# A change to a kernel

A Trainium2 kernel in raw Bass. Each change is traced through the code before it is run; then its result is given, and at the end why.

## The inputs

From the reference program:

~~~python
D_MODEL = 1024
BATCH = 1
SEQ = 256
DEPTH = 1
PLE_DIM = 256
D_FF = 2816
FFN_RES_WEIGHT = 0.5
NORM_EPS = 1e-6
Q_BLOCK = 128
MLA_HEADS = 8
MLA_NOPE = 64
MLA_ROPE = 32
MLA_QK = MLA_NOPE + MLA_ROPE
MLA_V = 64
Q_LORA = 384
KV_LORA = 256
ROPE_BASE = 10000.0
SB_HEADS = 8
SB_HEAD_DIM = 64
SB_WIDTH = SB_HEADS * SB_HEAD_DIM
MLA_WIDTH = MLA_HEADS * MLA_V
COL_CQ = Q_LORA
COL_CKV = KV_LORA
COL_KROPE = MLA_ROPE
COL_SB = 3 * SB_WIDTH
COL_GATES = 2 * D_MODEL
IN_COLS = COL_CQ + COL_CKV + COL_KROPE + COL_SB + COL_GATES
SPLITS = list(np.cumsum([COL_CQ, COL_CKV, COL_KROPE, COL_SB])[:])
DEPTH_2 = 2
N_A_LAYERS = DEPTH_2 // 2
N_B_LAYERS = DEPTH_2 - N_A_LAYERS
N_HEADS = 16
HEAD_DIM = 64
N_KV_GROUPS = 4
HEADS_PER_GROUP = N_HEADS // N_KV_GROUPS
D_FF_2 = 4 * D_MODEL
CONV_WIDTH = 3
CMP_BLOCK = 32
CMP_STRIDE = 16
SEL_BLOCK = 64
SEL_TOP_N = 16
WINDOW = 512
PHI_HIDDEN = 256
N_BUCKETS = 32
MAX_DISTANCE = 128
EPS = 1e-6
NEG_INF = -1e30
FORCED_SCORE = 1e9
def setup_inputs(seed=0):
    out = dict(first_inputs(seed))
    for name, value in second_inputs(seed + 1).items():
        if name != "x":
            out[name + "_2"] = value
    return out
def setup_inputs(seed=0):
    import zlib
    import numpy as np
    out = dict(_drawn_inputs(seed))
    spreads = {}
    factors = {'ffn1_norm': 5.319,
     'mix_norm': 4.787,
     'q_latent_norm': 8.0,
     'kv_latent_norm': 8.0,
     'q_head_norm': 8.0,
     'k_head_norm': 8.0,
     'ffn2_norm': 16.116,
     'ple_norm': 200.0,
     'kv_norm_2': 10.466,
     'cmp_pe_k_2': 200.0,
     'cmp_pe_v_2': 155.781,
     'rel_bias_2': 9.742,
     'norm_mix_2': 3.404,
     'norm_mlp_2': 8.0,
     'p': 5.334,
     'w_ple_gate': 7.445,
     'w_ple_proj': 5.198}
    for name, (base, spread) in spreads.items():
        noise = np.random.default_rng([zlib.crc32(name.encode()), seed]).standard_normal(out[name].shape)
        drawn = base * np.exp(spread * noise) if base else spread * noise
        out[name] = __import__('jax').numpy.asarray(drawn.astype(out[name].dtype))
    for name, factor in factors.items():
        out[name] = (out[name] * factor).astype(out[name].dtype)
    return out
~~~

## The kernel

This version passes the check below. Parts that the changes do not touch are left out, as marked.

~~~python
from contextlib import ExitStack
import numpy as np
import concourse.bass as bass
from concourse import mybir
F32 = mybir.dt.float32
F32R = mybir.dt.float32r
BF16 = mybir.dt.bfloat16
I32 = mybir.dt.int32
ALU = mybir.AluOpType
ACT = mybir.ActivationFunctionType
AX = mybir.AxisListType
P = 128
S = 256
D = 1024
KT = D // P
FF = 2816 // P
MF = 4096 // P // 2
EPS = 1e-6
NEG = -1e30
RING = 3
CH = 2048
HEADS, NOPE, ROPE = 8, 64, 32
QK = NOPE + ROPE
NCMP = S // 16 - 1
NVALID0 = 7
G_HEADS = 16
PAIRS = G_HEADS // 2
LINE = 384
SKEW = LINE + 1
UPDATES = 4
# ... lines 31 to 39 left out
N_CHUNKS = _at
assert N_CHUNKS % RING == 0
NSA_Q = [C[f"nsa_q{j}"] for j in range(4)]
PHI = [C["phi_k"], C["phi_k"] + 1, C["phi_v"], C["phi_v"] + 1]
NSA_Q_BANK = (3, 6, 7, 5)
PHI_BANK = (1, 4)
PLE_GATE = [C["ple_gate0"]] + [C["ple_gate"] + j for j in range(3)]
# ... lines 47 to 60 left out
N_SMALL = _at
# ... lines 62 to 68 left out
N_CONST = _at
ACC, TURN, SUMS = 0, 4, 7
HID = {"ffn1": 0, "ffn2": FF, "mlp0": 2 * FF, "mlp1": 2 * FF + MF}
UPS = {"ffn1": FF, "ffn2": FF, "mlp0": MF, "mlp1": MF}
TILES = {"ffn1": FF, "ffn2": FF, "mlp0": 2 * MF, "mlp1": 2 * MF}
# ... lines 74 to 77 left out
ENDS = {"ffn1": 0, "ffn2": KT - 1}
SLOTS = (2, 0, 1)
DOWN_BANKS = (6, 0, 1, 2, 3, 0, 1, 2)
UPD = {"ffn1": 0, "mix": 8, "ffn2": 12, "ple": 20, "mix0": 24, "mlp0": 28, "kv": 36, "mlp1": 40, "final": 48}
NORMS = ["ffn1", "mix", "c_q", "c_kv", "head", "ffn2", "ple", "mix0", "mlp0", "kv", "mlp1", "final"]
NO = {n: i for i, n in enumerate(NORMS)}
# ... lines 84 to 88 left out
DRAIN = {"latent": 0, "sb": 3, "gates": 7, "conv": 15}
def down_of(stage, i):
    return C[stage] + UPS[stage] + i // 16, i // TILES[stage], i % TILES[stage] == TILES[stage] - 1
class Steps:
    def __init__(self, eng, sem):
        self.eng, self.sem, self.n = eng, sem, 0
    def inc(self, ins):
        ins.then_inc(self.sem, 1)
        self.n = self.n + 1
    def wait(self):
        self.eng.wait_ge(self.sem, self.n)
    def done(self, ins):
        self.inc(ins)
        self.wait()
def program(nc, x_t, p_t, positions, weights, small, consts, rel_bias, bias_rows, bias_skew, out):
    with ExitStack() as ctx:
        def sb(name, shape, dt=F32):
            return ctx.enter_context(nc.sbuf_tensor(name, shape, dt))
        def sem(name):
            return ctx.enter_context(nc.semaphore(name))
        bank = ctx.enter_context(nc.psum_tensor("bank", [P, 8, 512], F32))
# ... lines 110 to 119 left out
        heads = sb("heads", [P, 16, S])
# ... lines 121 to 137 left out
        mv = sb("mv", [P, 2, 512])
# ... lines 139 to 152 left out
        setup = sem("setup")
# ... lines 154 to 164 left out
        r_head, bc_ready, normed, k_raw, kr_ready, kr_done = (
            sem("r_head"), sem("bc_ready"), sem("normed"), sem("k_raw"), sem("kr_ready"), sem("kr_done"))
        m_scores, m_max, m_exp, m_prob, m_pt, m_ptc, m_pv = (
            sem("m_scores"), sem("m_max"), sem("m_exp"), sem("m_prob"), sem("m_pt"), sem("m_ptc"), sem("m_pv"))
        s_z, s_abs, s_min, s_ln, s_l, s_e, s_x, s_a, s_pv = (
            sem("s_z"), sem("s_abs"), sem("s_min"), sem("s_ln"), sem("s_l"), sem("s_e"), sem("s_x"), sem("s_a"),
            sem("s_pv"))
        merged_done = sem("merged_done")
# ... lines 173 to 190 left out
        def col(name, i=0, n=1):
            return par[:, SM[name] + i:SM[name] + i + n]
        def cst(name, n, i=0):
            return con[:, CN[name] + i:CN[name] + i + n]
        ident = cst("ident", P)
        flat = lambda t: t[:, :, :].rearrange("p a b -> p (a b)")
        x_flat, sq_flat, y_flat = flat(x_f), flat(sq), flat(y_f)
        x_hlf = x_hl[:, :, :, :].rearrange("p a b c -> p (a b c)")
        x_hf, x_lf = x_hlf[:, 0:KT * S], x_hlf[:, KT * S:2 * KT * S]
        by_l = lambda ap: ap.rearrange("p (l n) -> p l n", l=16)
        phi_second, phi_sum = second[0:60, 0, :, :], second[0:60, 1, :, :]
        two = lambda ap: ap.rearrange("p (a b) -> p a b", a=2)
        r_two = r_sb[:, :].rearrange("p (a b) -> p a b", a=1).to_broadcast([P, 2, S])
        m_p = [x_flat[:, 384 * i:384 * i + 384] for i in range(2)]
        m_t = [x_flat[:, 768 + 384 * i:1152 + 384 * i] for i in range(2)]
        s_t1 = x_flat[:, 1536:1920]
        s_t2, s_m, s_lm = (sq_flat[:, 384 * i:384 * i + 384] for i in range(3))
        s_p = [sq_flat[:, 1152 + 384 * i:1536 + 384 * i] for i in range(2)]
        v_cmp = mv[:, 0, 0:64]
        c_stat = mv[:, 1, 160:288].rearrange("p (a q h) -> p a q h", a=4, q=2)
        k_cmp = mv[:, 1, 0:64].rearrange("p (j e n) -> p j e n", j=2, e=2)
        nsa_g = mv[:, 1, 64:160].rearrange("p (a b) -> p a b", a=2)
        cmp_hid = sv[:, 0, 0:240].rearrange("p (w k n) -> p w k n", w=2, k=2)
        phi_h = sv[0:60, 1, :].rearrange("p (w n) -> p w n", w=2)
        second_flat = second[:, :, :, :].rearrange("p a b c -> p (a b c)")
        n_far = [x_flat[:, 0:1024], x_flat[:, 1024:2048], second_flat]
        n_own = [flat(t_ab), flat(hid_f), flat(nsa_p)]
        n_stat = [stat[:, 32 * i:32 * i + 32].rearrange("p (m q e b) -> p m q e b", m=4, q=2, e=2)
                  for i in range(3)]
        c_p = y_flat[:, 0:1024].rearrange("p (q t g n) -> p q t g n", q=2, t=4, g=4)
        c_t = y_flat[:, 1024:2048]
        c_n = (NVALID0, NCMP)
        k_rs, kr_cos, kr_sin = t_ab[:, 0, :], hid_f[64:128, 0, :], hid_f[64:128, 1, :]
        q_mult, lat_sq = second[:, 0, 0, :], second[:, 0, 1, :]
        rope_keys, rope_query = rope_tab[:, 0, :], rope_tab[:, 1, :]
        z_bank = (1, 3)
        sb_q, sb_k = y_f[:, 0:4, :], y_f[:, 4:8, :]
        gate = gate_or_bias
        lat_raw = heads[:, 0:5, :]
        n_q, n_ks, n_kw, n_vs, n_vw = heads[:, 0:8, :], heads[:, 8:10, :], heads[:, 10:12, :], heads[:, 12:14, :], heads[:, 14:16, :]
        def gate_parts(s):
            both = w_hi[:, s, 0:KT * P].rearrange("p (k b n) -> p k b n", k=KT, b=2)
            return both[:, :, 0, :], both[:, :, 1, :], raw[:, s, 0:KT * 64].rearrange("p (k n) -> p k n", k=KT)
        def n_parts(k):
            t, e = k // 2, k % 2
            far, own = n_far[t % 3][:, 512 * e:512 * e + 512], n_own[t % 3][:, 256 * e:256 * e + 256]
            return far[:, 0:256], far[:, 256:512], own[:, 0:128], own[:, 128:256]
        def n_scaled(eng, t, q):
            ap, n = (n_own[t % 3], 128) if q == 0 else (n_far[t % 3], 256)
            ap = ap.rearrange("p (e b n) -> p e b n", e=2, b=2)
            fac = n_stat[t % 3][:, 3, q, :, :].rearrange("p e (b n) -> p e b n", n=1).to_broadcast([P, 2, 2, n])
            return eng.tensor_tensor(ap, ap, fac, ALU.mult)
# ... lines 243 to 248 left out
        def _(sp):
# ... lines 250 to 263 left out
            sp.wait_ge(stored, 16 * UPDATES)
        @block.gpsimd
        def _(pool):
            for n, (t, value) in enumerate(((ones[:, :], 1.0), (zeros[:, :], 0.0), (v_pad[:, :, :], 0.0),
                                            (relb[32:33, :], NEG), (rope_query[0:64, :], 1.0))):
                if n >= 1:
                    pool.wait_ge(setup, n)
                nc.gpsimd.memset(t, value).then_inc(setup, 1)
            pool.wait_ge(setup, 5)
            def low(stage):
                b = HID[stage]
                for j in range(UPS[stage]):
                    pool.wait_ge(hid_hi, b + j + 1)
                    if stage in ("ffn1", "ffn2"):
                        at, src = slice(j, j + 1), hid_f[:, 0:1, :]
                    else:
                        at, src = slice(2 * j, 2 * j + 2), hid_f[:, :, :]
                    nc.gpsimd.tensor_tensor(hidden[:, at, 1, :], src, hidden[:, at, 0, :].bitcast(F32),
                                            ALU.subtract).then_inc(hid_lo, 1)
            low("ffn1")
            pool.wait_ge(bias_ready, 1)
            pool.dma_start(bias_rows.ap(), bias_1d[:, :]).then_inc(bias_out, 16)
            pool.wait_ge(bias_out, 16)
            pool.dma_start(bass.AP(tensor=bias_skew, offset=0, ap=[[P * SKEW, G_HEADS], [SKEW, P], [1, LINE]]),
                           bass.AP(tensor=bias_rows, offset=0, ap=[[LINE, G_HEADS], [0, P], [1, LINE]])
                           ).then_inc(bias_out, 16)
            pool.wait_ge(bias_out, 32)
            pool.wait_ge(m_pv, 2 * HEADS)
            pool.dma_start(heads[:, 0:2, :], p_t).then_inc(p_in, 16)
            pool.wait_ge(p_in, 16)
            low("ffn2")
            low("mlp0")
            pool.wait_ge(chunk_used, C["mlp0"] + 2 * MF)
            toeplitz = bass.AP(tensor=bias_skew, offset=P - 1, ap=[[LINE, P], [P * SKEW, G_HEADS], [1, S]])
            pool.dma_start(gate_or_bias[:, :, :], toeplitz).then_inc(bias_in, 16)
            pool.wait_ge(bias_in, 16)
            pool.wait_ge(op_lo, PC["mix1"] + 1)
            nc.gpsimd.memset(blk_k[:, :, :, 60:64].bitcast(F32), 0.0).then_inc(setup, 1)
            nc.gpsimd.memset(blk_v[:, :, :, 60:64].bitcast(F32), 0.0).then_inc(setup, 1)
            pool.wait_ge(op_lo, PC["blk_v"] + 1)
            nc.gpsimd.memset(y_flat[:, 0:1024], 0.0).then_inc(setup, 1)
            for t in range(PAIRS - 1):
                pool.wait_ge(n_fac, t + 1)
                n_scaled(nc.gpsimd, t, 0).then_inc(n_own_done, 1)
                n_scaled(nc.gpsimd, t, 1).then_inc(n_far_done, 1)
            low("mlp1")
        @block.scalar
        def _(act):
            st = Steps(act, act_step)
            def split(c, s, turn):
                act.wait_ge(raw_landed[s], 16 * turn)
                dst, src = w_hi[:, s, :], raw[:, s, :]
                if c is not None and c == C["nsa_gate"]:
                    dst, src = gate_parts(s)[0], gate_parts(s)[2]
                nc.scalar.activation(dst, src, ACT.Copy).then_inc(hi_split, 1)
            def nxt(c):
                if c + RING < N_CHUNKS:
                    act.wait_ge(chunk_used, c + 1)
                    split(c + RING, c % RING, (c + RING) // RING + 1)
            def nxt_in(c0, j, i, step):
                c = c0 + j
                act.wait_ge(chunk_used, i * step + (c + 1))
                split(None, c % RING, i * (step // RING) + (c // RING + 2))
            def hi(dst, src, full_sem=None, full_value=None, free=None):
                if full_sem is not None:
                    act.wait_ge(full_sem, full_value)
                if free is not None:
                    act.wait_ge(chunk_used, free)
                nc.scalar.activation(dst, src, ACT.Copy).then_inc(op_hi, 1)
            def gained_hi(dst, src, name, a, b):
                for t in range(a, b):
                    ins = nc.scalar.activation(dst[:, t - a, :], src[:, t - a, :], ACT.Copy, scale=col(name, t))
                ins.then_inc(op_hi, 1)
            def rsqrt(name, rows=slice(0, P), load=True):
                if load:
                    nc.scalar.preload_act_table_set("natural_log_exp_and_others")
                act.wait_ge(ms_ready, NO[name] + 1)
                st.done(nc.scalar.activation(t_a[rows, :], t_m[rows, :], ACT.Ln))
                nc.scalar.activation(t_exp[rows, :], t_a[rows, :], ACT.Exp, scale=-0.5).then_inc(r0_ready, 1)
# ... lines 343 to 356 left out
            def square(j):
                nc.scalar.activation(sq[:, 2 * j:2 * j + 2, :], h[:, 2 * j:2 * j + 2, :],
                                     ACT.Square).then_inc(sq_ready, 1)
            def norm(name, dst, free=None, chunks=(), last_chunk=None):
                operand(name, dst, free, chunks)
                if last_chunk is not None:
                    nxt(last_chunk)
                rsqrt(name)
            def second_half(stage, n, dst, src):
                nc.scalar.activation(dst, src, ACT.Copy).then_inc(second_out, 1)
# ... lines 367 to 457 left out
            def m_front(hd):
                act.wait_ge(m_max, hd + 1)
                for q in range(2):
                    c = slice(0, 128) if q == 0 else slice(128, 384)
                    o = 4 * (hd % 2) + q
                    nc.scalar.activation(m_p[hd % 2][:, c], m_p[hd % 2][:, c], ACT.Exp, scale=q_scale[:, q, hd:hd + 1],
                                         bias=stat[:, 8 + o:9 + o], accum_out=stat[:, 16 + o:17 + o]).then_inc(m_exp, 1)
            for hd in range(HEADS + 1):
                if hd < HEADS:
                    act.wait_ge(s_z, hd + 1)
                    if hd >= 1:
                        act.wait_ge(s_l, hd)
                    nc.scalar.activation(s_t1, bank[:, z_bank[hd % 2], 0:384], ACT.Abs).then_inc(s_abs, 1)
                    act.wait_ge(s_abs, hd + 1)
                    st.done(nc.scalar.activation(s_t1, s_t1, ACT.Exp, scale=-1.0))
                    nc.scalar.activation(s_t2, s_t1, ACT.Ln, bias=1.0).then_inc(s_ln, 1)
                    m_front(hd)
                if hd >= 1:
                    act.wait_ge(s_x, hd)
                    nc.scalar.activation(s_p[(hd - 1) % 2], s_p[(hd - 1) % 2], ACT.Exp).then_inc(s_a, 1)
                    act.wait_ge(m_pt, hd)
# ... lines 479 to 516 left out
            def conv_turn(i):
                nxt_in(c0, 0, i, 3)
                nxt_in(c0, 1, i, 3)
                act.wait_ge(conv_full, i + 1)
                nc.scalar.activation(y_h[:, bass.ds(i * 2, 2), :], y_f[:, bass.ds(i * 2, 2), :], ACT.Copy).then_inc(op_hi, 1)
                nxt_in(c0, 2, i, 3)
# ... lines 523 to 546 left out
            def phi_gate(w):
                act.wait_ge(chunk_used, PHI[2 * w + 1] + 1)
                nc.scalar.activation(phi_second[:, w, :], bank[64:124, PHI_BANK[w], 0:256], ACT.Copy).then_inc(phi_low, 1)
                act.wait_ge(phi_full, w + 1)
                if w == 1:
                    act.wait_ge(phi_hid, 1)
                nc.scalar.activation(t_exp[0:60, :], phi_sum[:, w, :], ACT.Sigmoid).then_inc(phi_sig, 1)
# ... lines 554 to 560 left out
            def n_exps(k):
                act.wait_ge(n_max, k + 1)
                ns = n_stat[k // 2 % 3]
                for m, ap in enumerate(n_parts(k)):
                    q, e, b = 1 - m // 2, k % 2, m % 2
                    nc.scalar.activation(ap, ap, ACT.Exp, scale=-1.0, bias=ns[:, 1, q, e, b:b + 1],
                                         accum_out=ns[:, 2, q, e, b:b + 1]).then_inc(n_exp, 1)
            def n_copies(t):
                act.wait_ge(n_pt, 2 * t + 1)
                if t >= 2:
                    act.wait_ge(n_pv, t - 1)
                nc.scalar.activation(nsa_t[:, t % 2, 0, 0:512], bank[:, 5, :], ACT.Copy).then_inc(n_ptc, 1)
                if t % 2 == 0:
                    act.wait_ge(n_pt, 2 * t + 2)
                    nc.scalar.activation(nsa_t[:, t % 2, :, 512:768], two(bank[:, 7, :]), ACT.Copy).then_inc(n_ptx, 1)
            def v_in(w):
                act.wait_ge(chunk_used, C["v_att"] + w + 1)
                for t in range(2):
                    nc.scalar.activation((n_vs, n_vw)[w][:, t, :], bank[:, 6 + w, t * 256:t * 256 + 256], ACT.Copy,
                                         scale=r_tok[:, 0, t:t + 1]).then_inc(v_done, 1)
# ... lines 581 to 593 left out
            for t in range(2, PAIRS + 2):
# ... lines 595 to 599 left out
                if t == 2:
                    act.wait_ge(c_pt, 1)
                    nc.scalar.activation(c_t[:, 512:1024], bank[:, 1, :], ACT.Copy).then_inc(c_ptc, 1)
                if t in (5, 7, 9):
                    m = (t - 5) // 2
# ... lines 605 to 611 left out
        def _(dve):
            st = Steps(dve, dve_step)
            V = nc.vector
            def split(s, count):
                dve.wait_ge(hi_split, count)
                V.tensor_tensor(w_lo[:, s, :], raw[:, s, :], w_hi[:, s, :].bitcast(F32), ALU.subtract).then_inc(lo_split, 1)
            def nxt(c):
                if c + RING == C["nsa_gate"]:
                    g_hi, g_lo, g_raw_ = gate_parts(c % RING)
                    dve.wait_ge(hi_split, c + RING + 1)
                    V.tensor_tensor(g_lo, g_raw_, g_hi.bitcast(F32), ALU.subtract).then_inc(lo_split, 1)
                elif c + RING < N_CHUNKS:
                    split(c % RING, c + RING + 1)
            def nxt_in(c0, j, i, step):
                split((c0 + j) % RING, i * step + (c0 + j + RING + 1))
            made = [0]
            def lo(dst, src, hi_part):
                made[0] += 1
                dve.wait_ge(op_hi, made[0])
                V.tensor_tensor(dst, src, hi_part.bitcast(F32), ALU.subtract).then_inc(op_lo, 1)
            def rsqrt(name, ss, width=D, r_out=None, last=None):
                dve.wait_ge(ss_ready, NO[name] + 1)
                V.tensor_scalar(t_m[:, :], ss, 1.0 / width, EPS, ALU.mult, ALU.add).then_inc(ms_ready, 1)
                newton(name, r_out, last)
            def newton(name, r_out, last=None):
                dve.wait_ge(r0_ready, NO[name] + 1)
                st.done(V.tensor_tensor(t_a[:, :], t_exp[:, :], t_exp[:, :], ALU.mult))
                st.done(V.scalar_tensor_tensor(out=t_a[:, :], in0=t_a[:, :], scalar=-0.5, in1=t_m[:, :],
                                               op0=ALU.mult, op1=ALU.mult))
                ins = V.scalar_tensor_tensor(out=r_out, in0=t_a[:, :], scalar=1.5, in1=t_exp[:, :],
                                             op0=ALU.add, op1=ALU.mult)
                if last is None:
                    st.done(ins)
                else:
                    ins.then_inc(last, 1)
            def gained_lo(dst, src, hi_part, name, a, b):
                made[0] += 1
                dve.wait_ge(op_hi, made[0])
                for t in range(a, b):
                    ins = V.scalar_tensor_tensor(out=dst[:, t - a, :], in0=src[:, t - a, :], scalar=col(name, t),
                                                 in1=hi_part[:, t - a, :].bitcast(F32), op0=ALU.mult,
                                                 op1=ALU.subtract)
                ins.then_inc(op_lo, 1)
            def operand_piece(name, d_h, d_l, j):
                assert made[0] == PC[name] + j
                a = slice(2 * j, 2 * j + 2)
                gained_lo(d_l[:, a, :], h[:, a, :], d_h[:, a, :], name, 2 * j, 2 * j + 2)
            def sum_step(name, j):
                dve.wait_ge(sq_ready, SQ[name] + j + 1)
                st.done(V.tensor_tensor(sq[:, 0:2, :], sq[:, 0:2, :], sq[:, 2 * j:2 * j + 2, :], ALU.add))
                if j == 3:
                    V.tensor_tensor(sq[:, 0, :], sq[:, 0, :], sq[:, 1, :], ALU.add).then_inc(sum_ready, 1)
            def sum_tiles(name):
                for j in range(1, 4):
                    sum_step(name, j)
            def update_piece(scale, j):
                hj = h[:, 2 * j:2 * j + 2, :]
                V.scalar_tensor_tensor(out=hj, in0=two(bank[:, ACC + j, :]), scalar=scale, in1=hj, op0=ALU.mult,
                                       op1=ALU.add).then_inc(h_upd, 1)
            def project_out(stage, following, d_h, d_l):
                c = C[stage]
                for j in range(4):
                    dve.wait_ge(chunk_used, c + j + 1)
                    update_piece(1.0, j)
                    if j >= 1:
                        operand_piece(following, d_h, d_l, j - 1)
                    if j < 3:
                        nxt(c + j)
                operand_piece(following, d_h, d_l, 3)
                sum_tiles(following)
                nxt(c + 3)
            def factor(name, bk=SUMS):
                rsqrt(name, bank[:, bk, 0:S], r_out=r_sb[:, :])
# ... lines 685 to 753 left out
            def rope_tables():
                dve.wait_ge(rope_sin, 1)
                st.done(V.tensor_scalar(rope_keys, rope_keys, cst("sign", 1), None, ALU.mult))
                dve.wait_ge(setup, 5)
                V.tensor_copy(rope_query[64:96, :], rope_keys[64:96, :])
                st.done(V.tensor_copy(rope_query[96:128, :], rope_keys[0:32, :]))
                V.scalar_tensor_tensor(out=q_mult, in0=rope_query, scalar=col("q_head"), in1=r_lat[:, 0, :],
                                       op0=ALU.mult, op1=ALU.mult)
            def latent_squares():
                for i, rows in enumerate((slice(0, 64), slice(64, 128))):
                    ins = V.scalar_tensor_tensor(out=lat_sq[rows, :], in0=r_lat[rows, i, :], scalar=1.0 / QK,
                                                 in1=r_lat[rows, i, :], op0=ALU.mult, op1=ALU.mult)
                st.done(ins)
            def rotary_key():
                V.scalar_tensor_tensor(out=kr_cos, in0=k_rs[64:128, :], scalar=col("k_rot")[64:128],
                                       in1=rope_keys[64:128, :], op0=ALU.mult, op1=ALU.mult)
                st.done(V.scalar_tensor_tensor(out=kr_sin, in0=k_rs[0:64, :], scalar=col("k_rot")[0:64],
                                               in1=rope_keys[0:64, :], op0=ALU.mult, op1=ALU.mult))
                V.tensor_tensor(kr_cos, kr_cos, kr_sin, ALU.add).then_inc(kr_ready, 1)
# ... lines 773 to 845 left out
            def keys_in(t):
                b = two(bank[:, 4 + t, :])
                dve.wait_ge(sq_ready, SQ["head"] + t + 6)
                for e in range(2):
                    k = heads[0:NOPE, 8 + 4 * t + e:8 + 4 * t + e + 3:2, :]
                    rows = slice(64 * e, 64 * e + 64)
                    lat = r_lat[rows, 1:2, :].to_broadcast([64, 2, S])
                    V.scalar_tensor_tensor(out=k, in0=b[rows], scalar=col("k_head")[rows], in1=lat, op0=ALU.mult,
                                           op1=ALU.mult).then_inc(qk_raw, 1)
            def normed_keys(p):
                dve.wait_ge(bc_ready, p // 2 + 1)
                y = heads[:, 8 + 2 * p:10 + 2 * p, :]
                V.tensor_tensor(y, y, two(bank[:, key_bank[p], :]), ALU.mult).then_inc(normed, 1)
# ... lines 859 to 870 left out
            for t in range(2):
                V.tensor_scalar(mv[:, t, :], bank[:, 2 + t, :], r_tok[:, 1, t:t + 1], None, ALU.mult).then_inc(qk_raw, 1)
            for p in range(2, 4):
                normed_keys(p)
            def gate_raw(j):
                dve.wait_ge(chunk_used, C["gates"] + j + 1)
                V.tensor_tensor(gate[:, 2 * j:2 * j + 2, :], two(bank[:, 6 + j % 2, :]), r_two,
                                ALU.mult).then_inc(drained, 1)
            def gates_in(j):
                gate_raw(j)
                nxt(C["gates"] + j)
            dve.wait_ge(rq_done, 2)
            for hd in range(HEADS + 1):
                o = 4 * (hd % 2)
                if hd < HEADS:
                    dve.wait_ge(s_z, hd + 1)
                    dve.wait_ge(s_abs, hd + 1)
                    V.tensor_scalar(s_m, bank[:, z_bank[hd % 2], 0:384], -1.0, 0.0, ALU.mult, ALU.min).then_inc(s_min, 1)
                    dve.wait_ge(m_scores, hd + 1)
                    mp = m_p[hd % 2]
                    if hd >= 2:
# ... lines 892 to 898 left out
                    V.tensor_tensor(stat[:, 8 + o:10 + o], stat[:, o:o + 2], q_minus[:, :, hd],
                                    ALU.mult).then_inc(m_max, 1)
                if hd >= 1:
                    dve.wait_ge(s_e, hd)
                    if hd >= 3:
                        dve.wait_ge(s_pv, hd - 2)
                    V.tensor_tensor(s_p[(hd - 1) % 2], bank[:, z_bank[(hd - 1) % 2], 0:384], cst("sb_neg", 384), ALU.add).then_inc(s_x, 1)
                if hd < HEADS:
                    dve.wait_ge(s_ln, hd + 1)
# ... lines 908 to 1022 left out
            def raw_in(w):
                dve.wait_ge(chunk_used, C["kv_raw"] + w + 1)
                V.tensor_tensor(kv_f[w][:, :, :], two(bank[:, TURN + w, :]), r_two, ALU.mult).then_inc(kv_done, 1)
            def blocks(w, halves):
                dve.wait_ge(kv_done, w + 1)
                pe = col("pe_k" if w == 0 else "pe_v", 0, 16)
                for half in halves:
                    for e in range(2):
                        rows = slice(64 * half, 64 * half + 64)
                        src = kv_f[w][64 * e:64 * e + 64, :, :].rearrange("p a (n l) -> p l a n", l=16)
                        dst = y_flat[rows, 960 * w:960 * w + 960].rearrange("p (l g n) -> p l g n", l=16, g=4)
                        V.tensor_tensor(dst[:, :, e:4:2, :], src[:, :, :, half:half + NCMP],
                                        pe[rows, :].rearrange("p (l a n) -> p l a n", a=1, n=1).to_broadcast(
                                            [64, 16, 2, NCMP]), ALU.add).then_inc(blk_ready, 1)
            def keys_in(w):
                dve.wait_ge(chunk_used, C["k_att"] + w + 1)
                V.tensor_tensor((n_ks, n_kw)[w], two(bank[:, (6, 0)[w], :]), r_two, ALU.mult).then_inc(kv_done, 1)
# ... lines 1040 to 1055 left out
            def query(j):
                dve.wait_ge(chunk_used, NSA_Q[j] + 1)
                V.scalar_tensor_tensor(out=n_q[:, 2 * j:2 * j + 2, :], in0=two(bank[:, NSA_Q_BANK[j], :]),
                                       scalar=0.125, in1=r_two, op0=ALU.mult, op1=ALU.mult).then_inc(q_done, 1)
# ... lines 1060 to 1074 left out
            def phi_silu(w):
                dve.wait_ge(phi_low, w + 1)
                V.tensor_tensor(phi_sum[:, w, :], bank[0:60, PHI_BANK[w], 0:256], phi_second[:, w, :],
                                ALU.add).then_inc(phi_full, 1)
                dve.wait_ge(phi_full, w + 1)
                dve.wait_ge(phi_sig, w + 1)
                V.tensor_tensor(phi_h[:, w, :], phi_sum[:, w, :], t_exp[0:60, :], ALU.mult).then_inc(phi_hid, 1)
# ... lines 1082 to 1102 left out
            def n_factors(t):
                ns, at = n_stat[t % 3], 3 * NSA_ORDER[2 * t] + 1
                g = nsa_g[:, :, :].rearrange("p q (e x) -> p q e x", e=4)[:, :, 2 * (t // 4):2 * (t // 4) + 2,
                                                                        at % 12:at % 12 + 2]
                dve.wait_ge(n_exp, 8 * t + 8)
                V.reciprocal(ns[:, 3], ns[:, 2]).then_inc(n_rec, 1)
                dve.wait_ge(n_rec, t + 1)
                V.tensor_tensor(ns[:, 3], ns[:, 3], g, ALU.mult).then_inc(n_fac, 1)
            def n_copies(t):
                dve.wait_ge(n_pt, 2 * t + 2)
                if t >= 2:
                    dve.wait_ge(n_pv, t - 1)
                V.tensor_copy(nsa_t[:, t % 2, 1, 0:512], bank[:, 6, :]).then_inc(n_ptd, 1)
                if t % 2 == 1:
                    V.tensor_copy(nsa_t[:, t % 2, :, 512:768], two(bank[:, 7, :])).then_inc(n_ptx, 1)
            dve.wait_ge(phi_t, 1)
            V.tensor_copy(sv[:, 0, 0:240], bank[:, 0, 0:240]).then_inc(phi_hid, 1)
            query(3)
            n_tops(0)
            n_tops(1)
            dve.wait_ge(phi_mm, 1)
            for e in range(2):
                rows = slice(64 * e, 64 * e + 64)
                src = bank[rows, 0, 256:288].rearrange("p (a b) -> p a b", a=2)
                ins = V.tensor_copy(k_cmp[rows, :, e, 0:NCMP], src[:, :, 0:NCMP])
            ins.then_inc(cmp_done, 1)
            for g in range(4):
                rows = slice(32 * g, 32 * g + NCMP)
                ins = V.tensor_copy(v_cmp[rows, :], bank[rows, 0, 320:384])
            ins.then_inc(cmp_done, 1)
            nxt(NSA_Q[3])
            n_factors(0)
            c_max, c_sum, c_rec, c_fac = (c_stat[:, m, :, :] for m in range(4))
            by_head = lambda ap: ap.rearrange("p (t g) -> p t g", t=4)
            dve.wait_ge(c_scores, 1)
            dve.wait_ge(setup, 8)
            for q in range(2):
                c = c_p[:, q, :, :, 0:c_n[q]]
                first = (159, 31)[q]
                bs = gate_or_bias[:, :, first:256:16].rearrange("p (g t) n -> p t g n", g=4)
                src = bank[:, q, :].rearrange("p (t g n) -> p t g n", t=4, g=4)[:, :, :, 0:c_n[q]]
                st.done(V.tensor_tensor(c, src, bs, ALU.add))
                st.done(V.tensor_reduce(by_head(c_max[:, q, :]), c, AX.X, ALU.max))
                mx = c_max[:, q, :].rearrange("p (t g n) -> p t g n", t=4, n=1).to_broadcast([P, 4, 4, c_n[q]])
                V.tensor_tensor(c, c, mx, ALU.subtract).then_inc(c_sub, 1)
            n_tops(2)
            n_tops(3)
            dve.wait_ge(c_exp, 2)
            for q in range(2):
                c = c_p[:, q, :, :, 0:c_n[q]]
                st.done(V.tensor_reduce(by_head(c_sum[:, q, :]), c, AX.X, ALU.add))
            st.done(V.reciprocal(c_rec, c_sum))
            for q in range(2):
                g0 = nsa_g[:, q, 0:48:3].rearrange("p (g t) -> p t g", g=4)
# ... lines 1157 to 1161 left out
            for t in range(2, PAIRS + 2):
# ... lines 1163 to 1173 left out
                if t == 2:
                    dve.wait_ge(c_pt, 1)
                    V.tensor_copy(c_t[:, 0:512], bank[:, 0, :]).then_inc(c_ptc, 1)
                if t == PAIRS + 1:
                    nxt(C["v_att"] + 1)
# ... lines 1179 to 1194 left out
        def _(pe):
            mm = nc.tensor.matmul
            def product(out_, s, c, m, x, start, stop, **kw):
                mm(out_, w_hi[:, s, c:c + m], x[:, 0, :], start=start, stop=False, **kw)
                mm(out_, w_hi[:, s, c:c + m], x[:, 1, :], start=False, stop=False, **kw)
                return mm(out_, w_lo[:, s, c:c + m], x[:, 0, :], start=False, stop=stop, **kw)
            def wide(out_, s, c, m, x, start, stop):
                kw = dict(skip_group_check=True)
                mm(out_, w_hi[:, s, c:c + m], x, start=start, stop=False, **kw)
                return mm(out_[:, 0:S], w_lo[:, s, c:c + m], x[:, 0, :], start=False, stop=stop, **kw)
            def arrived(count):
                pe.wait_ge(lo_split, count)
# ... lines 1207 to 1221 left out
            def two_pairs(c, banks, x, pieces, cut, between=None):
                n = NP[pieces]
                for a, b in ((0, cut), (cut, n)):
                    for j in range(2):
# ... lines 1226 to 1235 left out
                        if b == n:
                            last.then_inc(chunk_used, 1)
                            if j == 0 and between is not None:
                                between()
            def up(s, slot, x, pieces=None, first=False):
                if pieces is None:
                    for t in range(2):
# ... lines 1243 to 1272 left out
            def sum_squares(count, bk=SUMS, tile=0):
                pe.wait_ge(sum_ready, count)
                mm(bank[:, bk, 0:S], ones[:, :], sq[:, tile, :], start=True, stop=True).then_inc(ss_ready, 1)
            def transposed_factors(c, *srcs):
                pe.wait_ge(r_ready, c)
                for n, src in enumerate(srcs):
                    for t in range(2):
                        ins = nc.tensor.transpose(bank[:, SUMS, 256 * n + P * t:256 * n + P * t + P],
                                                  src[:, P * t:P * t + P], ident)
                ins.then_inc(rt_mm, 1)
# ... lines 1283 to 1308 left out
            def project(name, banks, x, piece, waits=None):
                for j, bk in enumerate(banks):
                    c = C[name] + j
                    arrived(c + 1)
                    if waits is not None and waits[j] is not None:
                        pe.wait_ge(drained, waits[j])
                    pair(c % RING, bk, x, piece if j == 0 else None).then_inc(chunk_used, 1)
            pe.wait_ge(setup, 4)
            feed_forward("ffn1", x_hl, 1)
            project("latent", [TURN], x_hl, "mix")
# ... lines 1319 to 1321 left out
            mm(bank[0:16, 6, 0:384], relb[:, :], con[0:33, CN["bucket"]:CN["bucket"] + 384], start=True,
               stop=True).then_inc(bias_mm, 1)
            for j in range(1, 3):
                c = C["latent"] + j
# ... lines 1326 to 1353 left out
            last.then_inc(k_raw, 1)
            kw = dict(skip_group_check=True)
            for hd in range(8):
                if hd % 2 == 0:
                    pe.wait_ge(sq_ready, SQ["head"] + hd // 2 + 2)
                rows = slice(32 * (hd % 2), 32 * (hd % 2) + 32)
                mm(bank[rows, SUMS, 0:S], cst("pick", 32, 31 - hd // 2), sq[:, hd, :], start=hd < 2, stop=hd >= 6, **kw)
            pe.wait_ge(sq_ready, SQ["head"] + 7)
            for o in range(4):
                rows = slice(64 + 32 * (o % 2), 96 + 32 * (o % 2))
                mm(bank[rows, SUMS, 0:S], cst("pick_two", 32, 31 - 2 * (o // 2)), x_f[:, o, :], start=o < 2, stop=o >= 2, **kw)
            mm(bank[:, SUMS, S:2 * S], con[64:96, CN["of_keys"]:CN["of_keys"] + P], x_f[64:96, 4, :], start=True,
               stop=True, **kw).then_inc(ss_ready, 1)
            pe.wait_ge(qk_raw, 2)
            tokens(s, lambda t: bank[:, 2 + t, :], 512, (3, 4), y_hl, [512, D + 512], True,
                   True).then_inc(chunk_used, 1)
            def gate_steps(a, b):
                for n in range(a, b):
# ... lines 1372 to 1383 left out
            def key_factors(first):
                for e in range(2):
                    for p in (first, first + 1):
                        at = 64 + 32 * (p % 2)
                        one = CN["ident"] + at + 2 * (p // 2) + e
                        row = con[at:at + 32, one:one + 1].to_broadcast([32, P])
                        ins = mm(bank[:, key_bank[p], e * S:e * S + S], row, t_b[at:at + 32, :], start=True, stop=True, **kw)
                ins.then_inc(bc_ready, 1)
            gate_steps(0, 8)
            pe.wait_ge(r_head, 1)
            for t in range(2):
                ins = nc.tensor.transpose(bank[:, 0, P * t:P * t + P], t_b[:, P * t:P * t + P], ident)
            ins.then_inc(rq_mm, 1)
            pe.wait_ge(qk_raw, 8)
            key_factors(0)
            gate_steps(8, 16)
            pe.wait_ge(rq_done, 2)
            pe.wait_ge(normed, 1)
            for hd in range(HEADS + 1):
                if hd < HEADS:
                    if hd >= 1:
                        pe.wait_ge(m_max, hd)
                    if hd == 1:
                        pe.wait_ge(normed, 4)
                    q, k = heads[:, hd, :], heads[:, 8 + hd, :]
                    mm(bank[:, 0, 0:128], q[:, 0:128], k[:, 0:128], start=True, stop=True)
                    mm(bank[:, 0, 128:384], q[:, 128:256], k, start=True, stop=True).then_inc(m_scores, 1)
                    if hd >= 2:
                        pe.wait_ge(s_x, hd - 1)
                    z = bank[:, z_bank[hd % 2], :]
                    r = slice(64 * (hd % 2), 64 * (hd % 2) + 64)
                    q, k = sb_q[r, hd // 2, :], sb_k[r, hd // 2, :]
                    mm(z[:, 0:256], k[:, 0:128], q, start=True, stop=False, **kw)
                    mm(z[:, 256:384], k[:, 128:256], q[:, 128:256], start=False, stop=False, **kw).then_inc(s_z, 1)
                if hd == 0:
                    pe.wait_ge(qk_raw, 10)
                    key_factors(2)
                    gate_steps(16, 32)
                if hd >= 1:
                    g = hd - 1
                    r = slice(64 * (g % 2), 64 * (g % 2) + 64)
                    pe.wait_ge(s_l, g + 1)
                    e = bank[:, z_bank[g % 2], :]
                    mm(e[:, 0:384], cst("tri", P), s_lm, start=False, stop=False, **kw)
                    mm(e[:, 128:256], ones[:, :], s_lm[:, 256:384], start=False, stop=True, **kw).then_inc(s_e, 1)
                    pe.wait_ge(m_prob, g + 1)
                    if g >= 1:
                        pe.wait_ge(m_ptc, g)
                    mp, b2 = m_p[g % 2], bank[:, 2, :]
                    for blk in range(3):
                        ins = nc.tensor.transpose(b2[:, blk * P:blk * P + P], mp[:, blk * P:blk * P + P], ident)
                    ins.then_inc(m_pt, 1)
                    gate_steps(gate_at[g], gate_at[g + 1])
                    cols = slice(g * 64, g * 64 + 64)
                    ob = 4 + g // 2 % 2
                    pe.wait_ge(m_ptc, g + 1)
# ... lines 1440 to 1443 left out
                    os, sp_ = bank[64 - 64 * (g % 2):128 - 64 * (g % 2), ob, S:2 * S], s_p[g % 2]
                    mm(om, mv[:, 0, cols], mt[:, 0:256], start=True, stop=False, **kw)
                    mm(os, sv[:, 0, cols], sp_[:, 0:256], start=True, stop=False, **kw)
                    mm(om[:, 128:256], mv[:, 1, cols], mt[:, 256:384], start=False, stop=True, **kw).then_inc(m_pv, 2)
                    mm(os[:, 128:256], sv[:, 1, cols], sp_[:, 256:384], start=False, stop=True, **kw).then_inc(s_pv, 1)
            gate_steps(124, 128)
            for half in range(2):
# ... lines 1451 to 1497 left out
            T = nc.tensor.transpose
            kw = dict(skip_group_check=True)
            def query(j):
                c = NSA_Q[j]
                arrived(c + 1)
                pair(c % RING, NSA_Q_BANK[j], y_hl, "mix1" if j == 0 else None).then_inc(chunk_used, 1)
            def n_score(t):
# ... lines 1505 to 1507 left out
                def piece(e, o, tok, keys):
                    r = slice(64 * e, 64 * e + 64)
                    return mm(o, n_q[r, t, tok], heads[r, keys[0], keys[1]], start=True, stop=True, **kw)
                q0, q1 = slice(0, 128), slice(128, 256)
                sel, win = (8 + j, slice(0, 256)), (10 + j, slice(0, 256))
                near = (slice(8 + j, 12, 2), slice(0, 128))
                piece(0, bank[:, 4, 0:256], q0, near).then_inc(n_near, 1)
                piece(1, bank[:, 3, 0:256], q1, sel)
# ... lines 1516 to 1529 left out
                        pe.wait_ge((n_ptc, n_ptd)[e], t)
                        pe.wait_ge(n_ptx, t)
                    a, b = bank[:, 5 + e, :], bank[:, 7, 256 * e:256 * e + 256]
                    T(a[:, 0:128], s0, ident)
                    T(a[:, 128:256], s1[:, 0:128], ident)
                    T(a[:, 256:384], w0, ident)
                    T(a[:, 384:512], w1[:, 0:128], ident)
                    T(b[:, 0:128], s1[:, 128:256], ident)
                    T(b[:, 128:256], w1[:, 128:256], ident).then_inc(n_pt, 1)
            def n_out(t):
                pe.wait_ge(n_ptc, t + 1)
                pe.wait_ge(n_ptd, t + 1)
                pe.wait_ge(n_ptx, t + 1)
                if t >= 4 and t % 2 == 0:
                    pe.wait_ge(op_lo, PC["o_nsa"] + t // 2 - 1)
                for part in range(5):
                    for e in range(2):
                        grp = 2 * (t // 4) + e
                        cols, own = slice(64 * grp, 64 * grp + 64), slice(32 * grp, 32 * grp + NCMP)
                        nt = nsa_t[:, t % 2, e, :]
                        o = bank[64 * e:64 * e + 64, t // 2 % 2, (t % 2) * S:(t % 2) * S + S]
                        if part == 0:
                            mm(o, n_vs[:, 0, cols], nt[:, 0:256], start=True, stop=False, **kw)
                        elif part == 1:
                            mm(o, n_vw[:, 0, cols], nt[:, 256:512], start=False, stop=False, **kw)
                        elif part == 2:
                            mm(o, v_cmp[own, :], c_t[own, (t % 4) * S:(t % 4) * S + S], start=False, stop=False, **kw)
                        elif part == 3:
                            mm(o[:, 128:256], n_vs[:, 1, cols], nt[:, 512:640], start=False, stop=False, **kw)
                        else:
                            ins = mm(o[:, 128:256], n_vw[:, 1, cols], nt[:, 640:768], start=False, stop=True, **kw)
                ins.then_inc(n_pv, 1)
            query(0)
            c = C["nsa_gate"]
            arrived(c + 1)
            for k in range(KT):
                both = w_hi[:, c % RING, P * k:P * k + P]
                mm(bank[:, 2, 0:S], both, y_h[:, k, :], start=k == 0, stop=False)
                last = mm(bank[:, 2, 0:S], both, y_l[:, k, :], start=False, stop=k == KT - 1)
            last.then_inc(chunk_used, 1)
            pe.wait_ge(kv_done, 3)
            query(1)
            pe.wait_ge(g_raw, 1)
            for t in range(2):
                ins = T(bank[:, 5, 48 * t:48 * t + 48], t_a[0:48, P * t:P * t + P],
                        con[0:48, CN["ident"]:CN["ident"] + 48])
            ins.then_inc(g_tr, 1)
            def compress(w):
                pe.wait_ge(op_lo, PC["blk_k"] + w + 1)
                for half in range(2):
                    c = PHI[2 * w + half]
                    arrived(c + 1)
                    for l in range(8):
                        o = bank[:, PHI_BANK[w], 0:256]
                        both = (blk_k, blk_v)[w][:, 8 * half + l, :, :].rearrange("p a b -> p (a b)")
                        wh, wl = (t[:, c % RING, l * 256:l * 256 + 256] for t in (w_hi, w_lo))
                        mm(o, both, wh, start=half == 0 and l == 0, stop=False)
                        last = mm(o, both, wl, start=False, stop=half == 1 and l == 7)
                    last.then_inc(chunk_used, 1)
            pe.wait_ge(setup, 7)
            compress(0)
            query(2)
# ... lines 1592 to 1603 left out
            for g in range(4):
                e = g % 2
                for k in range(2):
                    at = 256 + (g // 2) * 16
                    mm(bank[64 * e:64 * e + 64, 0, at:at + NCMP],
                       col("phi_k2", k * 64, 64), cmp_hid[:, 0, k, g * NCMP:(g + 1) * NCMP],
                       start=k == 0, stop=k == 1, **kw)
# ... lines 1611 to 1615 left out
            def value(w):
                c = C["v_att"] + w
                arrived(c + 1)
                tokens(c % RING, lambda t: bank[:, 6 + w, t * 256:t * 256 + 256], 256, range(KT), x_hl, 0, True,
                       True).then_inc(chunk_used, 1)
            pe.wait_ge(q_done, 3)
            value(0)
# ... lines 1623 to 1655 left out
NSA_ORDER = [(2 * (t // 4) + e) * 4 + t % 4 for t in range(8) for e in range(2)]
def make_constants():
    c = np.zeros((P, N_CONST), np.float32)
    def put(name, a, row=0):
        c[row:row + a.shape[0], CN[name]:CN[name] + a.shape[1]] = a
# ... lines 1661 to 1691 left out
    def add(a):
        a = a.reshape(P, -1)
        n = -(-a.shape[1] // CH) * CH
        a = np.concatenate([a, np.zeros((P, n - a.shape[1]), np.float32)], 1)
        chunks.extend(a[:, k:k + CH] for k in range(0, n, CH))
    def rows(a, kt=None):
        return a.reshape(-1, P, a.shape[1]).transpose(1, 0, 2)
    def pairs(a):
        for n in range(0, a.shape[1], 256):
            add(rows(a[:, n:n + 256]))
    def down(w_out):
        n = w_out.shape[0] // P
        add(w_out.reshape(n, P, KT, P).transpose(1, 2, 0, 3))
    def ffn(w_in, w_out):
        n = FF * P
        for f in range(FF):
            add(rows(np.concatenate([w_in[:, f * P:f * P + P], w_in[:, n + f * P:n + f * P + P]], 1)))
        down(w_out)
    def mlp(w1, w2):
        for j in range(MF):
            add(rows(w1[:, 256 * j:256 * j + 256]))
        down(w2)
# ... lines 1714 to 1771 left out
    def put(name, a):
        s[:a.shape[0], SM[name]:SM[name] + a.shape[1]] = a
# ... lines 1774 to 1787 left out
def kernel(**inputs):
# ... lines 1789 to 1802 left out
    aps = {k: nc.dram_tensor(k, a.shape, mybir.dt.from_np(a.dtype), kind="ExternalInput").ap()
           for k, a in arrays.items()}
    bias_rows = nc.dram_tensor("bias_rows", (16, 384), F32)
    bias_skew = nc.dram_tensor("bias_skew", (G_HEADS, P * SKEW), F32)
    out = nc.dram_tensor("out_t", (P, KT, S), F32, kind="ExternalOutput").ap()
# ... lines 1808 to 1812 left out
~~~

## The check

Each version is built for the chip and then run in the instruction-level simulator with its race detector on. The run must end, and the outputs must be finite and agree with the reference within bounds. A version can fail by a data race, a semaphore race, a deadlock, NaN or inf, wrong values, a read of memory that it has not written, or a refusal by the build. The simulator fills memory that was never written with NaN and refuses most reads of bytes that still belong to an earlier tile. The race detector takes semaphore waits and drains, with what follows from them, as order. Queue order serves between TensorE's matmuls and transposes, except in the row-tile case below; on another engine it does not order a compute instruction's write after an earlier compute instruction's read, whatever the distance. It also counts as data races, when nothing orders them, two engines on one PSUM bank and 32-partition quadrant, reads included; two matmuls from different row tiles of one tiling mode into one bank and quadrant; and two Pool instructions in which different Q7 cores both read or both write the same 16 partitions, the cores being counted from each operand's start partition. A wait on an engine's compute instruction covers its earlier compute instructions. Most reads of SBUF or PSUM bytes last written under another tensor's name are refused, padding included.

## Change 1, to the kernel above

~~~diff
--- before.py
+++ after.py
@@ -206,7 +206,7 @@
         s_t1 = x_flat[:, 1536:1920]
         s_t2, s_m, s_lm = (sq_flat[:, 384 * i:384 * i + 384] for i in range(3))
         s_p = [sq_flat[:, 1152 + 384 * i:1536 + 384 * i] for i in range(2)]
-        v_cmp = mv[:, 0, 0:64]
+        v_cmp = mv[:, 0, 0:256]
         c_stat = mv[:, 1, 160:288].rearrange("p (a q h) -> p a q h", a=4, q=2)
         k_cmp = mv[:, 1, 0:64].rearrange("p (j e n) -> p j e n", j=2, e=2)
         nsa_g = mv[:, 1, 64:160].rearrange("p (a b) -> p a b", a=2)
@@ -301,6 +301,7 @@
             nc.gpsimd.memset(blk_k[:, :, :, 60:64].bitcast(F32), 0.0).then_inc(setup, 1)
             nc.gpsimd.memset(blk_v[:, :, :, 60:64].bitcast(F32), 0.0).then_inc(setup, 1)
             pool.wait_ge(op_lo, PC["blk_v"] + 1)
+            nc.gpsimd.memset(v_cmp, 0.0).then_inc(setup, 1)
             nc.gpsimd.memset(y_flat[:, 0:1024], 0.0).then_inc(setup, 1)
             for t in range(PAIRS - 1):
                 pool.wait_ge(n_fac, t + 1)
@@ -1126,16 +1127,17 @@
                 src = bank[rows, 0, 256:288].rearrange("p (a b) -> p a b", a=2)
                 ins = V.tensor_copy(k_cmp[rows, :, e, 0:NCMP], src[:, :, 0:NCMP])
             ins.then_inc(cmp_done, 1)
+            dve.wait_ge(setup, 8)
             for g in range(4):
                 rows = slice(32 * g, 32 * g + NCMP)
-                ins = V.tensor_copy(v_cmp[rows, :], bank[rows, 0, 320:384])
+                ins = V.tensor_copy(v_cmp[rows, 64 * g:64 * g + 64], bank[rows, 0, 320:384])
             ins.then_inc(cmp_done, 1)
             nxt(NSA_Q[3])
             n_factors(0)
             c_max, c_sum, c_rec, c_fac = (c_stat[:, m, :, :] for m in range(4))
             by_head = lambda ap: ap.rearrange("p (t g) -> p t g", t=4)
             dve.wait_ge(c_scores, 1)
-            dve.wait_ge(setup, 8)
+            dve.wait_ge(setup, 9)
             for q in range(2):
                 c = c_p[:, q, :, :, 0:c_n[q]]
                 first = (159, 31)[q]
@@ -1401,6 +1403,13 @@
             pe.wait_ge(normed, 1)
             for hd in range(HEADS + 1):
                 if hd < HEADS:
+                    if hd >= 2:
+                        pe.wait_ge(s_x, hd - 1)
+                    z = bank[:, z_bank[hd % 2], :]
+                    r = slice(64 * (hd % 2), 64 * (hd % 2) + 64)
+                    q, k = sb_q[r, hd // 2, :], sb_k[r, hd // 2, :]
+                    mm(z[:, 0:256], k[:, 0:128], q, start=True, stop=False, **kw)
+                    mm(z[:, 256:384], k[:, 128:256], q[:, 128:256], start=False, stop=False, **kw).then_inc(s_z, 1)
                     if hd >= 1:
                         pe.wait_ge(m_max, hd)
                     if hd == 1:
@@ -1408,13 +1417,6 @@
                     q, k = heads[:, hd, :], heads[:, 8 + hd, :]
                     mm(bank[:, 0, 0:128], q[:, 0:128], k[:, 0:128], start=True, stop=True)
                     mm(bank[:, 0, 128:384], q[:, 128:256], k, start=True, stop=True).then_inc(m_scores, 1)
-                    if hd >= 2:
-                        pe.wait_ge(s_x, hd - 1)
-                    z = bank[:, z_bank[hd % 2], :]
-                    r = slice(64 * (hd % 2), 64 * (hd % 2) + 64)
-                    q, k = sb_q[r, hd // 2, :], sb_k[r, hd // 2, :]
-                    mm(z[:, 0:256], k[:, 0:128], q, start=True, stop=False, **kw)
-                    mm(z[:, 256:384], k[:, 128:256], q[:, 128:256], start=False, stop=False, **kw).then_inc(s_z, 1)
                 if hd == 0:
                     pe.wait_ge(qk_raw, 10)
                     key_factors(2)
@@ -1545,7 +1547,7 @@
                 for part in range(5):
                     for e in range(2):
                         grp = 2 * (t // 4) + e
-                        cols, own = slice(64 * grp, 64 * grp + 64), slice(32 * grp, 32 * grp + NCMP)
+                        cols = slice(64 * grp, 64 * grp + 64)
                         nt = nsa_t[:, t % 2, e, :]
                         o = bank[64 * e:64 * e + 64, t // 2 % 2, (t % 2) * S:(t % 2) * S + S]
                         if part == 0:
@@ -1553,7 +1555,7 @@
                         elif part == 1:
                             mm(o, n_vw[:, 0, cols], nt[:, 256:512], start=False, stop=False, **kw)
                         elif part == 2:
-                            mm(o, v_cmp[own, :], c_t[own, (t % 4) * S:(t % 4) * S + S], start=False, stop=False, **kw)
+                            mm(o, v_cmp[:, cols], c_t[:, (t % 4) * S:(t % 4) * S + S], start=False, stop=False, **kw)
                         elif part == 3:
                             mm(o[:, 128:256], n_vs[:, 1, cols], nt[:, 512:640], start=False, stop=False, **kw)
                         else:
~~~

### Trace

1. The diff, hunk by hunk.
 - `v_cmp` grows from `mv[:, 0, 0:64]` to `mv[:, 0, 0:256]`.
 - Pool gains `memset(v_cmp, 0.0)` before the `y_flat` memset and increments `setup` once more.
 - DVE waits for `setup` 8 before the four `v_cmp` copies, which now go to columns `64*g`; the later wait becomes 9.
 - In PE's head loop the `z` pair (banks 1 and 3, `s_z`) moves above the waits on `m_max` and `normed` and above the bank 0 scores.
 - In `n_out`, part 2 takes all 128 rows and columns `cols` instead of rows `own`.

2. Does the wider `v_cmp` overlap a live tensor? Its 256 columns fit `mv` `[P, 2, 512]`. The printed `c_stat`, `k_cmp` and `nsa_g` all sit in `mv[:, 1, ...]`. The earlier readers of `mv[:, 0, cols]` are the MLA matmuls. Pool passed `wait_ge(m_pv, 2 * HEADS)`, 16, long before, and each head adds 2 after its slot 0 read. No printed overlap exists.

3. `setup` counts: five initial memsets, `blk_k` 6, `blk_v` 7, `v_cmp` 8, `y_flat` 9. PE's wait for 7 is unchanged, DVE's 8 covers `v_cmp`, and 9 covers `y_flat`. All increments come from Pool. Both new neighbours start at partition 0, so each Q7 core keeps its own partitions. The memset needs `op_lo` of `blk_v`, which the old DVE wait for 8 also needed. No cycle follows.

4. Are the full-row operands defined and correct? `c_p` views 1024 columns as 2·4·4·32, so each group owns 32 rows after transposition. Its padding comes from the `y_flat` memset. `c_t` is copied in two halves over all partitions. For group 2, columns 128:192 of `v_cmp` are nonzero only in rows 64:79, and the other rows are memset zeros. The K=128 product therefore equals the old K=15 one, given finite `c_t`. The exp and final scale of `c_p` are partly left out, but zero rows cancel finite padding. DVE's copies keep their partitions, 32g to 32g+14, and are fp32.

5. The moved `z` pair, first trip. At `hd` 0, `rq_done` 2 and `normed` 1 precede it in both versions, and it writes bank 1. Only the two score matmuls change places. `key_factors(2)` and `gate_steps(16, 32)` then follow.

6. A middle trip, `hd` 4: `s_x` 3 is waited for, and DVE's third `s_x` instruction reads bank `z_bank[0]` for head 2, the last reader of bank 1. ACT's `s_abs` read is earlier, and DVE waited on it. The `m_max` wait adds nothing for this bank. At `hd` 7, `s_x` 6 closes head 5's bank 3 in the same way. DVE needs `s_z` before it produces `m_max`, so the earlier `z` causes no deadlock.

7. `hd` 1 has no `s_x` wait. The old order was `wait_ge(m_max, 1)`, `wait_ge(normed, 4)`, scores, then `z` into bank 3. The new order writes bank 3 with neither wait. What did they protect? Head 1's keys are `heads[:, 9, :]`, which `normed_keys(0)` writes, so `normed` 1 would do for head 1's data; 4 covers the later heads' keys and may also point to banks.

8. Which banks do pairs 2 and 3 use? The values of `key_bank` are left out. `key_factors(2)` waits for `qk_raw` 10, the increment of DVE's second `mv` drain, `bank[:, 2 + t, :]`, so it evidently waits for banks 2 and 3. Bank 0 holds head 0's scores, bank 1 the open `z`, bank 6 and bank 7 the gate work. Pairs 2 and 3 come from row tiles 64 and 96, so they need two banks. `key_bank[1]` is not yet free, only `normed` 1 having been waited for. Banks 2 and 3 fit best, and one of the pairs then uses bank 3.

9. Does anything else order DVE's `normed_keys(2)` and `normed_keys(3)` before `z` at `hd` 1? DVE runs them after the two `mv` drains and before its head loop. PE's remaining path is `gate_steps(16, 32)`, whose body is left out. It needs `lo_split` of the second gate chunk, which comes from `nxt(C["gates"] - 2)`; no printed `nxt` stands between the `mv` drains and `normed_keys(3)`. The first `drained` of the gates comes later still. The `m_max` 1 wait would cover both reads, but it now follows the matmul.

10. The consequence: PE writes bank 3 while DVE may read key factors there. The Trainium skill, "PSUM — Partial Sum Buffer", says two engines on one bank and quadrant at once raise a collision, without arbitration. The overwrite is also an unordered write after a read.

11. The `v_cmp` rewrite closes on counts and zeros. The forecast is a data race on bank 3 at `hd` 1, resting on the strong inference about `key_bank`; the remaining doubt is that unprinted tuple and `gate_steps`.

Verdict before the run: it fails with a data race (chance of passing: 10 in 100).

### Result

The version failed with a data race.

~~~text
PsumBankConflict: PSUM bank conflict (core 0): PE WRITE(bank) and the earlier DVE READ(bank) both use PSUM bank 3, partitions 0-31, and nothing orders them: the earlier instruction is DVE instruction #266 and engine PE is only synchronized with DVE instructions through #264.
Prior Instruction I-2652 : DVE TensorTensor wait:S[bc_ready]>=2 out=[dt.float32@heads_set+3584:[[4096, 128], [1, 512]]] in=[dt.float32@heads_set+3584:[[4096, 128], [1, 512]], dt.float32@bank_set+1536:[[4096, 128], [1, 512]]] op=AluOpType.mult  update:S[normed]++1
Current Instruction I-6242 :  PE Matmult out=[dt.float32@bank_set+1536:[[4096, 128], [1, 256]]] in=[dt.float32@y_f_set+131072:[[2048, 64], [1, 256]], dt.float32@y_f_set+132096:[[2048, 64], [1, 128]]] start_tensor_calc=True stop_tensor_calc=False tile_size=(64, 128) tile_position=(64, 0) 
~~~

## Trying a fix

Steps 7 to 10 found this fault. DVE #266, the reader at heads offset 3584 (tile 14), is `normed_keys(3)`, `p` 3; its bank offset 1536 is bank 3. PE, synchronized through #264, writes `z` there at `hd` 1. `normed` 4 must precede that write.

~~~diff
--- before.py
+++ after.py
@@ -1406,4 +1406,6 @@
                     if hd >= 2:
                         pe.wait_ge(s_x, hd - 1)
+                    if hd == 1:
+                        pe.wait_ge(normed, 4)
                     z = bank[:, z_bank[hd % 2], :]
                     r = slice(64 * (hd % 2), 64 * (hd % 2) + 64)
@@ -1413,6 +1415,4 @@
                     if hd >= 1:
                         pe.wait_ge(m_max, hd)
-                    if hd == 1:
-                        pe.wait_ge(normed, 4)
                     q, k = heads[:, hd, :], heads[:, 8 + hd, :]
                     mm(bank[:, 0, 0:128], q[:, 0:128], k[:, 0:128], start=True, stop=True)
~~~

The wait for `normed` 4 now precedes the first `z` write to bank 3 and still covers the scores after it. Its producers need only `key_factors(2)`, issued at `hd` 0, and run before DVE's head loop, so no cycle arises. Later trips keep their `s_x` waits. The remaining risk is a second fault hidden by this one, in left-out users of `mv` or in the padding of `c_t`; the counts of `setup` close. Chance of passing: 88 in 100.

The patched version passed the check.

The pass confirms that `normed` 4 before the `z` pair closes the race in the simulator; the patched version was not run on a chip. The patch cures the fault and keeps the lift except past that one wait at `hd` 1. Waiting there for `m_max` 1 would also serve, holding `z` longer. The forecast's "need only `key_factors(2)`" is false: `wait_ge(bc_ready, p // 2 + 1)` makes pairs 0 and 1 need `key_factors(0)`, issued earlier.

## Why change 1 failed

The deciding rule, in the check and in the Trainium skill's page "PSUM — Partial Sum Buffer", is that accesses by two engines to one bank and quadrant need an order; the hardware does not arbitrate. Before the change, `pe.wait_ge(m_max, hd)` and `pe.wait_ge(normed, 4)` both stood ahead of `z`, and either covered the read. A chip is exposed too, though whether the accesses would overlap after `gate_steps(16, 32)` was not run.

The trace in hindsight. Steps 7 and 9 decided it, and they hold: no `s_x` wait at `hd` 1, and both covering waits behind the `z` write. Recounted, head 1's keys need only `normed_keys(0)`, and head 5's bank at `hd` 7 is closed by `s_x` 6.

Step 8 inferred bank 3 without the left-out `key_bank` values; the message confirms it for pair 3. One of its grounds, that `key_bank[1]` is not yet free with only `normed` 1 waited for, is false if `normed_keys(1)` stands in left-out lines ahead of the `mv` drains, as the printed order indicates: the wait for `qk_raw` 10 then covers that read, since a wait on an engine's compute instruction covers its earlier compute instructions. Step 9 left the body of `gate_steps` open; the message shows that it brings no order as far as the read. The `v_cmp` rewrite, closed in steps 2 to 4, stays in the patched version, whose pass supports that closing in the simulator.

To carry over. When a matmul moves above semaphore waits, list every access by another engine to its PSUM bank, read or write, that those waits covered, including accesses from before the loop, and check every trip on which the loop's own reuse wait does not yet apply.
